# A change to a kernel

A Trainium2 kernel in Tile. Each change is traced through the code before it is run; then its result is given, and at the end why.

## The inputs

From the reference program:

~~~python
D_MODEL = 1024
BATCH = 1
SEQ = 256
DEPTH = 1
GLA_HEADS = 4
GLA_DK = 128
GLA_DV = 128
GLA_RANK = 16
GLA_TAU = 16.0
GLA_CHUNK = 16
DIL_PATTERNS = ((128, 1), (512, 4), (2048, 16))
DIL_GROUPS = 3
DIL_HEADS = 4
DIL_DH = 128
DIL_BLOCK = 128
N_GROUPS = 4
EXPERTS_PER_GROUP = 8
N_EXPERTS = N_GROUPS * EXPERTS_PER_GROUP
TOP_K = 2
D_EXPERT = 512
MOE_BLOCK = 128
EPS = 1e-6
GLA_QK_W = GLA_HEADS * GLA_DK
GLA_V_W = GLA_HEADS * GLA_DV
DIL_W = DIL_HEADS * DIL_DH
SPLIT_SIZES = (GLA_QK_W, GLA_QK_W, GLA_V_W, GLA_V_W, GLA_RANK) + (DIL_W,) * (3 * DIL_GROUPS)
IN_COLS = sum(SPLIT_SIZES)
SPLIT_POINTS = tuple(int(v) for v in np.cumsum(SPLIT_SIZES)[:-1])
ALIBI_SLOPES = tuple(2.0 ** (-8.0 * (i + 1) / (DIL_GROUPS * DIL_HEADS)) for i in range(DIL_GROUPS * DIL_HEADS))
DEPTH_2 = 2
HEAD_DIM = 64
A_HEADS = D_MODEL // 256
B_HEADS = D_MODEL // 256
C_HEADS = D_MODEL // 128
A_WIDTH = A_HEADS * HEAD_DIM
B_WIDTH = B_HEADS * HEAD_DIM
C_WIDTH = C_HEADS * HEAD_DIM
def setup_inputs(seed=0):
    out = dict(first_inputs(seed))
    for name, value in second_inputs(seed + 1).items():
        if name != "x":
            out[name + "_2"] = value
    return out
def setup_inputs(seed=0):
    import zlib
    import numpy as np
    out = dict(_drawn_inputs(seed))
    spreads = {}
    factors = {'dil_k_norm_g': 4.219,
     'b_branch_gate': 4.479,
     'b_router_group': 8.0,
     'rw_k_k_2': 4.023,
     'router_b_2': 2.765}
    for name, (base, spread) in spreads.items():
        noise = np.random.default_rng([zlib.crc32(name.encode()), seed]).standard_normal(out[name].shape)
        drawn = base * np.exp(spread * noise) if base else spread * noise
        out[name] = jnp.asarray(drawn.astype(out[name].dtype))
    for name, factor in factors.items():
        out[name] = (out[name] * factor).astype(out[name].dtype)
    return out
~~~

## The kernel

This version passes the check below. Parts that the changes do not touch are left out, as marked.

~~~python
# ... lines 1 to 4 stand in the diff
F32 = mybir.dt.float32
F32R = mybir.dt.float32r
I32 = mybir.dt.int32
U32 = mybir.dt.uint32
AF = mybir.ActivationFunctionType
ALU = mybir.AluOpType
# ... lines 11 to 21 stand in the diff
            0.0014147585956379771, 0.00027438195552130044, 5.3213433420751244e-05, 1.0320288310677279e-05)
def _consts():
    f = np.float32
    i = np.arange(128)
    r, c = i[:, None], i[None, :]
    cst = {}
    cst["ident"] = (r == c).astype(f)
    cst["ones"] = np.ones((128, 128), f)
    cst["bones"] = (r // 64 == c // 64).astype(f)
    c0, cst = cst, {}
# ... lines 32 to 38 left out
    for t in range(2):
        m = []
        for window, d in DIL:
# ... lines 42 to 44 left out
            m.append(np.where(ok, -dist.astype(f), f(NEG)))
        cst[f"dm{t}"] = np.concatenate(m, 1).astype(f)
# ... lines 47 to 50 left out
    c1, cst = cst, {}
# ... lines 52 to 76 left out
    return c0, c1, cst
def _pack(d):
    off, o = {}, 0
    for k, v in d.items():
        off[k] = (o, v.shape[1])
        o += v.shape[1]
    return np.ascontiguousarray(np.concatenate([np.asarray(v, np.float32) for v in d.values()], 1)), off
def _fm(v):
    return np.ascontiguousarray(np.asarray(v).reshape(-1, 128).T)
def _kt(w, kc):
    c = w.shape[1]
    return w.reshape(kc, 128, c).transpose(1, 0, 2).reshape(128, kc * c)
def prep(I):
    I = {k: np.asarray(v) for k, v in I.items()}
    A = {}
    A["x"] = I["x"][0].T.reshape(8, 128, S)
    c0, c1, c2 = _consts()
    A["c0"], o0 = _pack(c0)
    A["c1"], o1 = _pack(c1)
# ... lines 96 to 98 left out
    pv["bbg"] = _fm(I["b_branch_gate"])
    pv["glag"] = _fm(I["gla_out_norm_g"])
# ... lines 101 to 113 left out
    sm1 = {"lr": _kt(w[:, 2048:2064], 8),
           "wr": _kt(np.concatenate([I["w_router_group"][0], I["w_router_expert"][0]], 1), 8),
           "wr2": _kt(I["router_w_2"][0], 8)}
    A["sm1"], osm1 = _pack(sm1)
    A["a2"] = np.concatenate([I["w_gla_a2"][0], I["b_gla_a"]], 0)
    A["wgv"] = _kt(w[:, 1024:1536], 8)
    A["wgh"] = np.stack([_kt(np.concatenate([w[:, o + 128 * h:o + 128 * h + 128] for o in (512, 0, 1536)], 1), 8)
                         for h in range(4)])
    A["wdh"] = np.stack([_kt(np.concatenate([w[:, 2064 + 1536 * g + 512 * j + 128 * h:][:, :128] for g in range(3)], 1), 8)
# ... lines 123 to 126 left out
    A["wb1"] = np.stack(ws)
# ... lines 128 to 136 left out
    for l in range(2):
# ... lines 138 to 141 left out
        kc, vc, ks, vs, kw, vw = [cb + 512 + 128 * j + b(128) for j in range(6)]
        wz.append(np.stack([_kt(w[:, idx], 8) for idx in (
            rb + b(512), rb + 512 + b(512), q, np.concatenate([kc, vc, ks, kw]),
            np.concatenate([vs, vw, 256 + b(256)]))]))
        wz5.append(_kt(w[:, np.concatenate([b(256), cb + 1280 + b(24)])], 8))
        cw = [I[n][l].reshape(2, 16, 64, 128).transpose(0, 2, 1, 3).reshape(128, 2048)
              for n in ("nsa_kc_w1_2", "nsa_vc_w1_2")]
        wc.append(np.concatenate(cw, 1))
        orows = np.concatenate([b(512), 512 + qperm])
        w = I["w_out_2"][l][orows]
        wo.append(np.stack([_kt(w[:, c:c + 512], 8) for c in (0, 512)]))
        w = I["ple_gate_w_2"][l]
        wpg.append(np.stack([_kt(w[:, c:c + 512], 8) for c in (0, 512)]))
        wpp.append(_kt(I["ple_proj_w_2"][l], 2))
# ... lines 156 to 160 left out
        sm2.append(a)
    for n, v in (("wz", wz), ("wz5", wz5), ("wc", wc), ("wo", wo), ("wpg", wpg), ("wpp", wpp), ("sm2", sm2)):
        A[n] = np.stack(v)
# ... lines 164 to 174 left out
    A = {k: np.ascontiguousarray(v) for k, v in A.items()}
    return A, dict(c0=o0, c1=o1, c2=o2, pv=opv, rows=orow, sm1=osm1, sm2=osm2)
class Bank:
    def __init__(self, k, t):
        self.k, self.t, self.q = k, t, set()
    def mm(self, out, lhsT, rhs, q=(0, 4), stop=True, **kw):
        qs = set(range(*q))
        new = not (qs & self.q)
        assert new or qs <= self.q
        self.q |= qs
        return self.k.nc.tensor.matmul(out, lhsT, rhs, start=new, stop=stop, skip_group_check=True, **kw)
    def tr(self, out, in_, ident):
        return self.k.nc.tensor.transpose(out, in_, ident)
# ... lines 188 to 193 left out
class Stream:
    def __init__(self, k, plan, base):
        self.k, self.plan, self.i, self.issued, self.tiles = k, plan, 0, 0, []
        self.pools, self.free, self.phase, self.last = [base], [RING], None, None
    def widen(self, pool, n, phase):
        self.pools.append(pool)
        self.free.append(n)
        self.phase = phase
        self.fill()
    def narrow(self):
        self.pools.pop()
        self.free.pop()
        self.last = None
    def fill(self):
        while self.issued < len(self.plan):
# ... lines 209 to 215 left out
            self.k.nc.sync.dma_start(t[:, :src.shape[-1]], src)
            self.tiles.append((j, t))
            self.issued += 1
    def get(self):
        if self.last is not None:
            self.free[self.last] += 1
        self.fill()
        self.last, t = self.tiles[self.i]
        self.tiles[self.i] = None
        self.i += 1
        return t
class Kern:
# ... lines 228 to 233 stand in the diff
        if func in (AF.Ln, AF.Exp):
            if self.actset != "le":
                self.nc.scalar.preload_act_table_set("natural_log_exp_and_others")
                self.actset = "le"
        elif func not in (AF.Square, AF.Copy, AF.Abs):
            self.actset = None
        return self.nc.scalar.activation(out, in_, func, **kw)
    def cp(self, out, in_):
        self.nc.scalar.copy(out, in_)
    def vec(self, name, j=0):
        o, n = self.off["pv"][name]
        return self.pv[:, o + j:o + j + 1]
    def row(self, name):
        o, n = self.off["rows"][name]
        return self.rows[:, o:o + n]
    def cst(self, name):
        which = next(w for w in ("c0", "c1", "c2") if name in self.off[w])
        o, n = self.off[which][name]
        return getattr(self, which)[:, o:o + n]
    def rstd(self, src, n, scale, eps, mul=1.0):
        nc = self.nc
        y = self.tmp.tile([128, 512], F32, name="rsy")[:, :n]
        t = self.tmp.tile([128, 512], F32, name="rst")[:, :n]
        nc.vector.tensor_scalar(src, src, scale, eps, op0=ALU.mult, op1=ALU.add)
        self.act(y, src, AF.Ln)
        self.act(y, y, AF.Exp, scale=-0.5)
        nc.vector.tensor_mul(t, y, y)
        nc.vector.tensor_mul(t, t, src)
        nc.vector.tensor_scalar(t, t, -0.5 * mul, 1.5 * mul, op0=ALU.mult, op1=ALU.add)
        nc.vector.tensor_mul(y, y, t)
        return y
    def hilo(self, h, l, src):
        self.nc.scalar.copy(h, src)
        self.nc.vector.tensor_sub(l, src, h.bitcast(F32))
    def norm(self, pool, x, g, raw=False):
        nc = self.nc
        b = self.bank()
        for k in range(8):
            sq = self.tmp.tile([128, S], F32, name="sq")
            self.act(sq, x[:, k], AF.Square)
            b.mm(b.t[:, :S], self.cst("ones"), sq)
        r = self.rstd(b.t[:, :S], S, 1.0 / D, 1e-6)
        if raw:
            h = pool.tile([128, 8, S], F32, name="hraw")
        else:
            hh = pool.tile([128, 8, S], F32R, name="hh")
            hl = pool.tile([128, 8, S], F32R, name="hl")
        for k in range(8):
            t = h[:, k] if raw else self.tmp.tile([128, S], F32, name="sq")
            nc.vector.scalar_tensor_tensor(t, x[:, k], self.vec(g, k), r, op0=ALU.mult, op1=ALU.mult)
            if not raw:
                self.hilo(hh[:, k], hl[:, k], t)
        return h if raw else (hh, hl)
    def wsplit(self, w, c0, n):
        h = self.wsp.tile([128, 1024], F32R, name="wh")
        l = self.wsp.tile([128, 1024], F32R, name="wl")
        self.hilo(h[:, :n], l[:, :n], w[:, c0:c0 + n])
        return h, l
    def weights(self, kc, ncol):
        per = max(1, 1024 // ncol)
        for half in range(2):
            w = self.W.get()
            for k0 in range(0, kc // 2, per):
                m = min(per, kc // 2 - k0)
                wh, wl = self.wsplit(w, k0 * ncol, m * ncol)
# ... lines 299 to 304 stand in the diff
        banks = [self.bank() for _ in range((nt + 1) // 2)]
        for k, wh, wl in self.weights(kc, ncol):
            for n in range(nt):
                s = slice(n * 128, n * 128 + 128)
                b = banks[n // 2]
                o = b.t[:, (n % 2) * S:(n % 2 + 1) * S]
# ... lines 311 to 316 stand in the diff
    def dense_tm(self, h, evict, kc=8, ncol=512):
        hh, hl = h
        banks = [self.bank() for _ in range(2)]
        for k, wh, wl in self.weights(kc, ncol):
            for t in range(2):
                ts = slice(128 * t, 128 * t + 128)
                o = banks[t].t[:, :ncol]
# ... lines 324 to 329 stand in the diff
        for j in range(2):
            def ev(n, p, j=j):
                o = x[:, 4 * j + n:4 * j + n + 2]
                self.nc.vector.tensor_add(o, p, o)
            self.dense_fm(h, ev)
    def plan(self):
        A, p = self.A, []
        half = lambda ap: [ap[:, i * (ap.shape[-1] // 2):(i + 1) * (ap.shape[-1] // 2)] for i in range(2)]
        for ph in self.phases:
            l = int(ph[-1]) if ph[-1].isdigit() else 0
            q = []
            if ph == "b1":
                q += [A["wgv"]] + [A["wgh"][i] for i in range(4)] + [A["wb1"][i] for i in range(2)]
                q += [A["wdh"][i] for i in range(12)] + [A["wb1"][i] for i in range(2, 8)]
            if ph == "moe1":
                for g in range(8):
                    q += [A["wgu"][8 * g + k] for k in range(8)] + [A["wdn"][4 * g + k] for k in range(4)]
            if ph == f"mix{l}":
                q += [A["wz"][l, i] for i in range(5)] + [A["wz5"][l], A["wc"][l]] + [A["wo"][l, i] for i in range(2)]
            if ph == "ffn0":
                for j in range(11):
                    q.append(A["f13"][j])
                    if j % 2 or j == 10:
                        q.append(A["f2"][:, (j // 2) * 4096:min((j // 2 + 1) * 4096, 22528)])
            if ph == f"ple{l}":
                q += [A["wpp"][l]] + [A["wpg"][l, i] for i in range(2)]
            p += [(ph, h) for ap in q for h in half(ap)]
            if ph == "ffn1":
# ... lines 358 to 361 left out
    def run(self):
        tc, nc, A = self.tc, self.nc, self.A
        with ExitStack() as ctx:
            pool = lambda name, bufs=1, **kw: ctx.enter_context(tc.tile_pool(name=name, bufs=bufs, **kw))
            self.keep = pool("keep")
            ring = pool("ring", RING)
            self.tmp = pool("tmp", 2)
# ... lines 369 to 372 left out
            for n in ("pv", "c0", "sm1"):
                setattr(self, n, self.keep.tile(list(A[n].shape), F32, name=n))
                nc.sync.dma_start(getattr(self, n), A[n])
            o, n = self.off["rows"]["brg"][0], 44
# ... lines 377 to 381 left out
            for ph in self.phases:
                l = int(ph[-1]) if ph[-1].isdigit() else 0
                wide, wsp = WIDE[ph]
                with ExitStack() as c:
                    if wide:
                        self.W.widen(c.enter_context(tc.tile_pool(name="ring" + ph, bufs=wide)), wide, ph)
                    self.wsp = c.enter_context(tc.tile_pool(name="wsp", bufs=wsp))
                    if ph == "b1":
                        self.block1(x)
                    elif ph == "moe1":
                        self.moe1(x)
# ... lines 393 to 395 left out
                        self.moe2(x) if l else self.ffn(x)
                    elif ph.startswith("ple"):
                        self.ple(l, x)
                    else:
                        self.final(x)
                if wide:
                    self.W.narrow()
            for k in range(8):
                nc.sync.dma_start(self.out[k], x[:, k])
# ... lines 405 to 499 stand in the diff
                b.tr(b.t[:, t * 128:t * 128 + 128], kin[:, t * 128:t * 128 + 128], ident)
            self.cp(ktm, b.t[:, :S].rearrange("p (t c) -> p t c", t=2))
            b = self.bank()
            for t in range(2):
# ... lines 504 to 509 stand in the diff
                ps = slice(32 * c, 32 * c + 32)
                kv = self.bank()
                kv.mm(kv.t[:, :128], ktm[ps, t], gv[ps, t, hs], tile_position=(32 * c, 0))
                T = work.tile([128, 128], F32, name="T", bufs=7)
                if n == 0:
                    self.cp(T, kv.t[:, :128])
                else:
# ... lines 517 to 589 stand in the diff
        oh = pool.tile([128, 2, n], F32, name=tag + "o")
        m2 = pool.tile([128, 2, 1], F32, name=tag + "n")
        bc = lambda a: a.to_broadcast([128, 2, n])
        nc.vector.tensor_reduce(m[:, :, 0], x, axis=AX.X, op=ALU.max)
        nc.vector.tensor_tensor(oh, x, bc(m), op=ALU.is_equal)
        rev = self.cst("rev")[:, :n][:, None, :].to_broadcast([128, 2, n])
        nc.vector.tensor_mul(oh, oh, rev)
        nc.vector.tensor_reduce(m2[:, :, 0], oh, axis=AX.X, op=ALU.max)
        nc.vector.tensor_tensor(oh, oh, bc(m2), op=ALU.is_equal)
        return m, oh
    def top2(self, pool, el, n):
        nc = self.nc
        m1, oh1 = self.first_max(pool, el, n, "t1")
        nc.vector.scalar_tensor_tensor(el, oh1, NEG, el, op0=ALU.mult, op1=ALU.add)
# ... lines 604 to 607 left out
        self.act(w[:, :, 1:2], d, AF.Exp)
        nc.vector.tensor_scalar(d, w[:, :, 1:2], 1.0, None, op0=ALU.add)
        nc.vector.reciprocal(w[:, :, 0:1], d)
        nc.vector.tensor_mul(w[:, :, 1:2], w[:, :, 1:2], w[:, :, 0:1])
        return oh1, oh2, w
    def slots(self, pool, oh1, oh2, w, n):
# ... lines 614 to 618 left out
        for t in range(2):
            nc.vector.tensor_scalar(Wt[:, t], oh1[:, t], w[:, t, 0:1], None, op0=ALU.mult)
            nc.vector.scalar_tensor_tensor(Wt[:, t], oh2[:, t], w[:, t, 1:2], Wt[:, t], op0=ALU.mult, op1=ALU.add)
        b = self.bank()
        for t in range(2):
            o = b.t[:, n * t:n * t + n]
            b.mm(o, self.cst("triu"), At[:, t])
            if t:
                b.mm(o, self.cst("ones"), At[:, 0])
        pv = b.t[:, :2 * n].rearrange("p (t e) -> p t e", t=2)
        nc.vector.scalar_tensor_tensor(ps, pv, 1.0, At, op0=ALU.add, op1=ALU.mult)
        nc.vector.tensor_scalar(ps, ps, -1.0, None, op0=ALU.add)
        return Wt, ps
    def overflow(self, pool, x, xs, rs, wo, fi, n, units, w13, w2):
# ... lines 633 to 636 left out
        with tc.For_i(0, rv, 1):
            b = self.bank()
            for t in range(2):
                b.tr(b.t[:n, 128 * t:128 * t + 128], wo[:, t], self.cst("ident"))
# ... lines 641 to 643 left out
            for t in range(2):
                dg = self.tmp.tile([128, S], F32, name="sq")
                nc.vector.tensor_scalar(dg[:, :128], self.cst("ident"), rs[:, t:t + 1], None, op0=ALU.mult)
                b.mm(b.t[:, 128 * t:128 * t + 128], self.cst("ones"), dg[:, :128])
            for k in range(8):
                nc.vector.tensor_mul(xs[:, k], xs[:, k], b.t[:, :S])
            def first():
                nc.vector.tensor_scalar(ec[:, 0:1], ec[:, 0:1], 4.0, None, op0=ALU.add)
            def unit(i, e):
                nc.vector.scalar_tensor_tensor(ec[:, 1:2], ec[:, 0:1], float(e), self.cst("pidx")[:32],
                                               op0=ALU.add, op1=ALU.is_equal)
                sel = self.wsp.tile([128, 1024], F32, name="wh")
                nc.vector.tensor_scalar(sel[:32, :128], self.cst("ones")[:32], ec[:, 1:2], None, op0=ALU.mult)
                bw = self.bank()
                bw.mm(bw.t[:, :S], sel[:n, :128], wT[:n])
                bg = [self.bank() for _ in range(2)]
                for k in range(0, 8, 2):
# ... lines 661 to 665 left out
                    for kk in range(2):
                        for a in range(2):
                            for c in range(2):
                                bg[a].mm(bg[a].t[:, S * c:S * c + S], wv[:, kk, a, 128 * c:128 * c + 128], xs[:, k + kk])
                t = self.tmp.tile([128, 2, S], F32, name="mt")
                self.act(t, bg[0].t.rearrange("p (c s) -> p c s", c=2), AF.Silu)
                nc.vector.tensor_mul(t, t, bg[1].t.rearrange("p (c s) -> p c s", c=2))
                wb = self.tmp.tile([128, S], F32, name="sq")
                nc.vector.tensor_copy(wb, bw.t[:, :S])
                nc.vector.tensor_tensor(t, t, wb[:, None, :].to_broadcast([128, 2, S]), op=ALU.mult)
                acc = [self.bank() for _ in range(4)]
# ... lines 677 to 688 left out
    def route_in(self, pool, work, x, g, wname, n, b0):
        nc = self.nc
        o, m = self.off["sm1"][wname]
        wr = self.sm1[:, o:o + m].rearrange("p (k c) -> p k c", k=8)
# ... lines 693 to 697 left out
        htm = [work.tile([128, 2, 1024], F32R, name="htm" + c) for c in "hl"]
        bs, bl = self.bank(), self.bank()
        for k in range(8):
            sq = self.tmp.tile([128, S], F32, name="sq")
            self.act(sq, x[:, k], AF.Square)
            nc.vector.tensor_scalar(xs[:, k], x[:, k], self.vec(g, k), None, op0=ALU.mult)
            for t in range(2):
                ts = slice(128 * t, 128 * t + 128)
                bs.mm(bs.t[:, t:t + 1], sq[:, ts], self.cst("ones")[:, 0:1])
                bl.mm(bl.t[:, n * t:n * t + n], xs[:, k, ts], wr[:, k])
        nc.vector.tensor_scalar(ra, bs.t[:, :2], 1.0 / D, 1e-6, op0=ALU.mult, op1=ALU.add)
        self.act(rs, ra, AF.Ln)
        self.act(rs, rs, AF.Exp, scale=-0.5)
        nc.vector.tensor_mul(rt, rs, rs)
        nc.vector.tensor_mul(rt, rt, ra)
        nc.vector.tensor_scalar(rt, rt, -0.5, 1.5, op0=ALU.mult, op1=ALU.add)
        nc.vector.tensor_mul(rs, rs, rt)
        for t in range(2):
            nc.vector.scalar_tensor_tensor(lg[:, t], bl.t[:, n * t:n * t + n], rs[:, t:t + 1], self.br[:, b0:b0 + n],
                                           op0=ALU.mult, op1=ALU.add)
        for t in range(2):
            for k0 in (0, 4):
                b = self.bank()
                for k in range(k0, k0 + 4):
                    b.tr(b.t[:, (k - k0) * 128:(k - k0 + 1) * 128], xs[:, k, 128 * t:128 * t + 128], self.cst("ident"))
                o = slice(k0 * 128, k0 * 128 + 512)
                self.act(htm[0][:, t, o], b.t, AF.Copy, scale=rs[:, t:t + 1])
                nc.vector.scalar_tensor_tensor(htm[1][:, t, o], b.t, rs[:, t:t + 1], htm[0][:, t, o].bitcast(F32),
                                               op0=ALU.mult, op1=ALU.subtract)
        return xs, rs, lg, htm
    def over_flag(self, pool, Wt, ps, n, cap):
# ... lines 729 to 733 left out
        nc.vector.tensor_reduce(cnt, wo, axis=AX.XY, op=ALU.max)
        nc.vector.tensor_mul(wo, wo, Wt)
        b = self.bank()
        b.mm(b.t[0:1, 0:1], cnt, self.cst("ones")[:, 0:1], q=(0, 1))
        nc.vector.tensor_scalar(fi, b.t[0:1, 0:1], 0.0, None, op0=ALU.is_gt)
        return wo, fi
    def moe1(self, x):
        tc, nc = self.tc, self.nc
        ident = self.cst("ident")
        with tc.tile_pool(name="m1", bufs=1) as pool:
            xg = pool.tile([128, 8, 1024], F32, name="xg")
            pw = pool.tile([128, 8, S], F32, name="pw")
            with tc.tile_pool(name="m1r", bufs=1) as work:
# ... lines 747 to 750 left out
                nc.vector.tensor_tensor(gp, lg[:, :, 0:4], gm.to_broadcast([128, 2, 4]), op=ALU.subtract)
                self.act(gp, gp, AF.Exp)
                el = work.tile([128, 2, 4, 8], F32, name="el")
                off = work.tile([128, 2, 4], F32, name="off")
                nc.vector.tensor_scalar(off, goh, -1.0, -NEG, op0=ALU.add, op1=ALU.mult)
                nc.vector.tensor_tensor(el, lg[:, :, 4:36].rearrange("p t (g e) -> p t g e", g=4),
                                        off[:, :, :, None].to_broadcast([128, 2, 4, 8]), op=ALU.add)
                oh1, oh2, w = self.top2(work, el.rearrange("p t g e -> p t (g e)"), 32)
                nc.vector.tensor_reduce(gs[:, :, 0], gp, axis=AX.X, op=ALU.add)
                nc.vector.reciprocal(gs, gs)
# ... lines 761 to 768 left out
                for n in range(2):
                    for k in range(8):
                        b = self.bank()
                        o = slice(512 * n, 512 * n + 512)
# ... lines 773 to 776 left out
                for t in range(2):
                    Pw = work.tile([128, 1024], F32, name="Pw", bufs=2)
                    nc.vector.tensor_tensor(v3(Pw), v3(P[:, t].bitcast(F32)), bc(Wt[:, t]), op=ALU.mult)
                    for g0 in (0, 4):
                        b = self.bank()
                        for g in range(g0, g0 + 4):
                            b.tr(b.t[:, (g - g0) * 128:(g - g0 + 1) * 128], Pw[:, g * 128:g * 128 + 128], ident)
                        self.cp(pw[:, g0:g0 + 4, 128 * t:128 * t + 128], b.t.rearrange("p (g c) -> p g c", g=4))
# ... lines 785 to 794 left out
            with tc.tile_pool(name="m1e", bufs=2) as work:
                for g in range(8):
                    acc = [self.bank() for _ in range(2)]
# ... lines 798 to 832 left out
    def rope(self, pool):
# ... lines 834 to 841 left out
        c1 = 6.28125
# ... lines 843 to 845 left out
        for nm, sh in (("cos", 0.25), ("sin", 0.0)):
# ... lines 847 to 860 left out
    def mix(self, l, x):
        tc, nc, A = self.tc, self.nc, self.A
        with tc.tile_pool(name="mix", bufs=1) as pool:
# ... lines 864 to 867 left out
            y = [[pool.tile([128, 2, S], F32R, name=f"yb{c}") for c in "hl"]]
            h = self.norm(pool, x, f"g_mix{l}")
            with tc.tile_pool(name="rw", bufs=1) as work:
                self.rwkv(work, h, y[0])
            with tc.tile_pool(name="nsa", bufs=1) as work:
                for n, m in (("ya", 2), ("yc", 4)):
                    y.append([work.tile([128, m, S], F32R, name=n + c) for c in "hl"])
# ... lines 875 to 879 left out
    def rwkv(self, work, h, out):
        nc, l = self.nc, self.l
        ident, bones = self.cst("ident"), self.cst("bones")
        V = lambda n, j=0: self.vec(f"{n}{l}", j)
        T = lambda nm, shape=(128, 2, S), dt=F32, **kw: work.tile(list(shape), dt, name=nm, **kw)
        z = T("z", (128, 8, S))
        def shift(n0):
            def ev(n, p):
                for i in range(p.shape[1]):
                    m = n0 + n + i
                    zt = T("zt", (128, S + 1), bufs=2)
                    d = self.tmp.tile([128, S], F32, name="sq")
                    nc.gpsimd.memset(zt[:, 0:1], 0.0)
                    self.cp(zt[:, 1:], p[:, i])
                    nc.vector.tensor_sub(d, zt[:, :S], zt[:, 1:])
                    nc.vector.scalar_tensor_tensor(z[:, m], d, V("rw_mu", m), zt[:, 1:], op0=ALU.mult, op1=ALU.add)
# ... lines 896 to 924 left out
        sq = self.tmp.tile([128, 2, S], F32, name="mt")
# ... lines 926 to 965 left out
        sc = T("sc", (128, 2, 4, 4, 128))
        nc.gpsimd.memset(sc, 0.0)
        rm = self.cst("rmask").bitcast(U32).rearrange("p (a s) -> p a s", a=2)
        for t in range(2):
            for hd in range(4):
                c, hf = divmod(hd, 2)
                hs = slice(64 * hf, 64 * hf + 64)
# ... lines 973 to 993 left out
                    nc.vector.tensor_tensor(M, bc4("ident"), X, op=ALU.subtract)
                    nc.vector.tensor_tensor(MT, LT, bc4("lm1t"), op=ALU.mult)
                    nc.vector.tensor_tensor(MT, bc4("ident"), MT, op=ALU.subtract)
# ... lines 997 to 1006 left out
        st = T("st", (128, 2, 64))
        for t in range(2):
# ... lines 1009 to 1015 left out
            if t:
                for hf in range(2):
                    b = self.bank()
                    hs = slice(64 * hf, 64 * hf + 64)
# ... lines 1020 to 1037 left out
            for c in range(2):
                b = self.bank()
                for hf in range(2):
                    hd = 2 * c + hf
# ... lines 1042 to 1046 left out
                if t:
                    for hf in range(2):
                        b = self.bank()
                        hs = slice(64 * hf, 64 * hf + 64)
# ... lines 1051 to 1054 left out
            if not t:
                dd = T("dd", (128, 2))
                nc.vector.tensor_mul(dd, dec[:, :, 0, 0], dec[:, :, 1, 1])
                for c in range(2):
                    b = self.bank()
                    for hf in range(2):
                        hd = 2 * c + hf
# ... lines 1062 to 1071 left out
        sq = self.tmp.tile([128, 2, S], F32, name="mt")
# ... lines 1073 to 1086 left out
    def nsa(self, work, h, ya, yc):
        nc, l = self.nc, self.l
        ident = self.cst("ident")
        T = lambda nm, shape, dt=F32, **kw: work.tile(list(shape), dt, name=nm, **kw)
# ... lines 1091 to 1094 left out
            t = self.tmp.tile([128, S], F32, name="sq")
# ... lines 1096 to 1104 left out
        kc, kr = T("kc", (128, 2, S)), T("kr", (128, 2, S))
# ... lines 1106 to 1118 left out
        hh, hl = h
        u, gt = T("u", (128, 2, S)), T("gt", (128, 2, 24))
        bu, bg = self.bank(), self.bank()
        for k, wh, wl in self.weights(8, 280):
# ... lines 1123 to 1126 left out
            for t in range(2):
                ts = slice(128 * t, 128 * t + 128)
# ... lines 1129 to 1143 left out
        sq = self.tmp.tile([128, 512], F32, name="mt")
# ... lines 1145 to 1149 left out
        self.act(rs, rs, AF.Exp, scale=-0.5)
# ... lines 1151 to 1164 left out
        for c in range(2):
            b = self.bank()
            for t in range(2):
                for hf in range(2):
                    hd = 2 * c + hf
# ... lines 1170 to 1172 left out
                    b.mm(o, self.cst("ones")[0:1, :64], bs[:, 128 * hd:128 * hd + 128], q=qd, tile_position=(0, 64 * hf))
            t = self.tmp.tile([128, S], F32, name="sq")
# ... lines 1175 to 1219 left out
        sc = 64 ** -0.5
        pm = self.cst("pmask")
        for t in range(2):
            ts = slice(128 * t, 128 * t + 128)
# ... lines 1224 to 1227 left out
            for g in range(2):
                hs = slice(64 * g, 64 * g + 64)
# ... lines 1230 to 1241 left out
            gv = gt[:, t].rearrange("p (h b) -> p h b", h=8)
# ... lines 1243 to 1250 left out
            for c in range(4):
                o = self.bank()
                for g in range(2):
                    hs = slice(64 * g, 64 * g + 64)
                    hd = 4 * g + c
# ... lines 1256 to 1262 left out
                    st = T("st", (128, 2, 3), bufs=2)
# ... lines 1264 to 1272 left out
                    for j in range(m):
                        i, jt = divmod(j, t + 1)
# ... lines 1275 to 1280 left out
                    for j in range(m):
                        i, jt = divmod(j, t + 1)
                        o.mm(ov, vsw[:, jt, 128 * i + 64 * g:128 * i + 64 * g + 64], pT[:, j], q=qd, tile_position=(0, 64 * g))
                self.hilo(yc[0][:, c, ts], yc[1][:, c, ts], o.t[:, :128])
    def ffn(self, x):
        tc, nc = self.tc, self.nc
        with tc.tile_pool(name="ffn", bufs=1) as pool, tc.tile_pool(name="ffnw", bufs=2) as work:
# ... lines 1288 to 1299 left out
            for j in range(11):
# ... lines 1301 to 1303 left out
                def ev(n, p):
                    if n == 0:
                        self.act(t, p, AF.Silu)
                    else:
                        nc.vector.tensor_mul(t, t, p)
                        self.hilo(fh, fl, t)
# ... lines 1310 to 1317 left out
    def ple(self, l, x):
        tc, nc = self.tc, self.nc
        with tc.tile_pool(name="ple", bufs=1) as pool:
# ... lines 1321 to 1327 left out
            for j in range(2):
                def ev(n, q, j=j):
                    t = self.tmp.tile([128, 2, S], F32, name="mt")
                    o = slice(4 * j + n, 4 * j + n + 2)
                    self.act(t, q, AF.Sigmoid)
                    nc.vector.tensor_mul(t, t, pp[:, o])
                    nc.vector.tensor_add(x[:, o], x[:, o], t)
                self.dense_fm(h, ev)
    def moe2(self, x):
        tc, nc = self.tc, self.nc
        ident = self.cst("ident")
        E, R = 8, 4 * CAP2
        with tc.tile_pool(name="m2", bufs=1) as pool:
            xg = [pool.tile([128, 8, R], F32, name=f"xg{c}") for c in range(2)]
            pt = pool.tile([128, 6, S], F32R, name="pt")
            wsl = pool.tile([128, 6], F32, name="wsl")
            with tc.tile_pool(name="m2r", bufs=1) as rt:
# ... lines 1345 to 1382 left out
            with tc.tile_pool(name="m2e", bufs=1) as work:
# ... lines 1384 to 1393 left out
                for c in range(2):
                    for j in range(11):
# ... lines 1396 to 1401 left out
                        ts = []
# ... lines 1403 to 1414 left out
                    for f in range(2):
# ... lines 1416 to 1422 left out
                        for r in range(3):
                            yh, yl = [work.tile([128, 512], F32R, name="y" + n, bufs=4) for n in "hl"]
                            sc = wsl[:, 3 * c + r:3 * c + r + 1]
# ... lines 1426 to 1445 left out
    def final(self, x):
        nc = self.nc
        b = self.bank()
        for k in range(8):
            sq = self.tmp.tile([128, S], F32, name="sq")
# ... lines 1451 to 1456 left out
def kernel(**inputs):
# ... lines 1458 to 1460 left out
    arrays, off = prep(inputs)
    nc = _bacc.Bacc("TRN2", target_bir_lowering=False, num_devices=1)
    A = {n: nc.dram_tensor(n, a.shape, mybir.dt.from_np(a.dtype), kind="ExternalInput").ap() for n, a in arrays.items()}
# ... lines 1464 to 1468 left out
~~~

## The check

Each version is built for the chip and then run in the instruction-level simulator with its race detector on. The run must end, and the outputs must be finite and agree with the reference within bounds. A version can fail by a data race, a semaphore race, a deadlock, NaN or inf, wrong values, a read of memory that it has not written, or a refusal by the build. The simulator fills memory that was never written with NaN and refuses most reads of bytes that still belong to an earlier tile. Tile gives a tile its slot at its first write; tiles of one tag take their slots in the order in which the code first writes them, while other ready work may be reordered; a deadlock over slots is found when the kernel is built. The race detector takes semaphore waits and drains, with what follows from them, as order. Queue order serves between TensorE's matmuls and transposes, except in the row-tile case below; on another engine it does not order a compute instruction's write after an earlier compute instruction's read, whatever the distance. It also counts as data races, when nothing orders them, two engines on one PSUM bank and 32-partition quadrant, reads included; two matmuls from different row tiles of one tiling mode into one bank and quadrant; and two Pool instructions in which different Q7 cores both read or both write the same 16 partitions, the cores being counted from each operand's start partition. A wait on an engine's compute instruction covers its earlier compute instructions. Most reads of SBUF or PSUM bytes last written under another tensor's name are refused, padding included.

## Change 1, to the kernel above

~~~diff
--- before.py
+++ after.py
@@ -1,4 +1,5 @@
 import numpy as np
+from collections import deque
 from contextlib import ExitStack
 import concourse.bass as bass
 from concourse import mybir
@@ -11,11 +12,11 @@
 AX = mybir.AxisListType
 PSUM = bass.MemoryType.PSUM
 D, S = 1024, 256
-RING = 3
+RING = 4
 SLOPES = tuple(2.0 ** (-8.0 * (i + 1) / 12) for i in range(12))
 DIL = ((128, 1), (512, 4), (2048, 16))
 NEG = -1e30
-WIDE = {"b1": (4, 3), "moe1": (8, 1), "mix0": (1, 2), "mix1": (1, 2), "ffn0": (4, 4), "ffn1": (7, 1),
+WIDE = {"b1": (0, 2), "moe1": (8, 1), "mix0": (1, 2), "mix1": (1, 2), "ffn0": (4, 4), "ffn1": (7, 1),
         "ple0": (4, 3), "ple1": (4, 3), "fin": (0, 1)}
 CAP1, CAP2 = 32, 96
 INV_FREQ = (1.0, 0.19394144415855408, 0.037613280117511749, 0.0072947740554809570,
@@ -228,6 +229,7 @@
     def __init__(self, tc, A, off, out, phases):
         self.tc, self.nc, self.A, self.off, self.out, self.phases = tc, tc.nc, A, off, out, phases
         self.actset = None
+        self.bg, self.rate = deque(), 1
     def bank(self):
         return Bank(self, self.psum.tile([128, 512], F32, name="ps"))
     def act(self, out, in_, func, **kw):
@@ -299,6 +301,25 @@
                 for k in range(m):
                     s = slice(k * ncol, (k + 1) * ncol)
                     yield half * (kc // 2) + k0 + k, wh[:, s], wl[:, s]
+    def beside(self, gen, late=False):
+        self.bg.append(gen)
+        if not late:
+            self.step(self.bg.pop())
+    def step(self, gen):
+        try:
+            next(gen)
+            self.bg.append(gen)
+        except StopIteration:
+            pass
+    def tick(self, n=1):
+        for _ in range(min(n, len(self.bg))):
+            self.step(self.bg.popleft())
+    def finish(self, gen):
+        for _ in gen:
+            pass
+    def drain(self):
+        while self.bg:
+            self.tick()
     def dense_fm(self, h, evict, kc=8, ncol=512):
         hh, hl = h
         nt = ncol // 128
@@ -311,6 +332,7 @@
                 b.mm(o, wh[:, s], hh[:, k])
                 b.mm(o, wh[:, s], hl[:, k])
                 b.mm(o, wl[:, s], hh[:, k])
+            self.tick(self.rate)
         for j, b in enumerate(banks):
             m = min(2, nt - 2 * j)
             evict(2 * j, b.t[:, :m * S].rearrange("p (a s) -> p a s", a=m))
@@ -324,6 +346,7 @@
                 banks[t].mm(o, hh[:, k, ts], wh)
                 banks[t].mm(o, hl[:, k, ts], wh)
                 banks[t].mm(o, hh[:, k, ts], wl)
+            self.tick(self.rate)
         for t in range(2):
             evict(t, banks[t].t[:, :ncol])
     def residual(self, h, x):
@@ -405,95 +428,109 @@
     def block1(self, x):
         tc, nc = self.tc, self.nc
         with tc.tile_pool(name="b1", bufs=1) as pool:
+            self.c1 = pool.tile(list(self.A["c1"].shape), F32, name="c1")
+            nc.gpsimd.dma_start(self.c1, self.A["c1"])
+            a2 = pool.tile([17, 512], F32, name="a2")
+            nc.gpsimd.dma_start(a2, self.A["a2"])
             h = self.norm(pool, x, "n1g")
-            self.c1 = pool.tile(list(self.A["c1"].shape), F32, name="c1")
-            nc.sync.dma_start(self.c1, self.A["c1"])
-            ogla = [pool.tile([128, 4, S], F32R, name="og" + c) for c in "hl"]
-            oatt = [pool.tile([128, 4, S], F32R, name="oa" + c) for c in "hl"]
+            og = [pool.tile([128, 4, S], F32R, name="og" + c) for c in "hl"]
+            oa = [pool.tile([128, 4, S], F32R, name="oa" + c) for c in "hl"]
             gates = pool.tile([128, 16, S], F32, name="gates")
-            def branch_gates(js):
-                for j in js:
+            graw = pool.tile([128, 4, S], F32, name="graw")
+            oraw = pool.tile([128, 4, S], F32, name="oraw")
+            with tc.tile_pool(name="att", bufs=2) as work:
+                self.gla(work, h, a2, oraw, graw)
+                self.dilated(work, h, oa)
+                def finish():
+                    self.act(gates[:, 0:8], gates[:, 0:8], AF.Sigmoid)
+                    for c in (slice(0, 2), slice(2, 4)):
+                        t = self.tmp.tile([128, 2, S], F32, name="mt")
+                        self.act(t, graw[:, c], AF.Sigmoid)
+                        nc.vector.tensor_mul(oraw[:, c], oraw[:, c], graw[:, c])
+                        nc.vector.tensor_mul(oraw[:, c], oraw[:, c], t)
+                        self.hilo(og[0][:, c], og[1][:, c], oraw[:, c])
+                        yield
+                for j in range(4):
                     def ev(n, p, j=j):
                         for i in range(2):
                             m = 4 * j + n + i
-                            self.act(gates[:, m], p[:, i], AF.Sigmoid, bias=self.vec("bbg", m))
+                            if j < 2:
+                                nc.vector.tensor_scalar(gates[:, m], p[:, i], self.vec("bbg", m), None, op0=ALU.add)
+                            else:
+                                self.act(gates[:, m], p[:, i], AF.Sigmoid, bias=self.vec("bbg", m))
                     self.dense_fm(h, ev)
-            with tc.tile_pool(name="gla", bufs=2) as work:
-                self.gla(work, h, ogla)
-                branch_gates((0, 1))
-            with tc.tile_pool(name="dil", bufs=2) as work:
-                self.dilated(work, h, oatt)
-                branch_gates((2, 3))
+                    if j == 1:
+                        self.drain()
+                        self.beside(finish())
+                self.drain()
             with tc.tile_pool(name="b1o", bufs=1) as work:
                 mg = work.tile([128, 8, S], F32, name="mg")
                 mh = work.tile([128, 8, S], F32R, name="mh")
                 ml = work.tile([128, 8, S], F32R, name="ml")
-                self.dense_fm(ogla, lambda n, p: nc.vector.tensor_mul(mg[:, n:n + 2], p, gates[:, n:n + 2]),
+                self.dense_fm(og, lambda n, p: nc.vector.tensor_mul(mg[:, n:n + 2], p, gates[:, n:n + 2]),
                               kc=4, ncol=1024)
                 def ev(n, p):
                     t = self.tmp.tile([128, 2, S], F32, name="mt")
                     nc.vector.tensor_mul(t, p, gates[:, 8 + n:10 + n])
                     nc.vector.tensor_add(t, t, mg[:, n:n + 2])
                     self.hilo(mh[:, n:n + 2], ml[:, n:n + 2], t)
-                self.dense_fm(oatt, ev, kc=4, ncol=1024)
+                self.dense_fm(oa, ev, kc=4, ncol=1024)
                 self.residual((mh, ml), x)
-    def gla(self, work, h, out):
+    def gla(self, work, h, a2, oraw, graw):
         nc = self.nc
         hh, hl = h
         ident = self.cst("ident")
-        o, n = self.off["sm1"]["lr"]
-        lr = self.sm1[:, o:o + n].rearrange("p (k c) -> p k c", k=8)
-        lrh = work.tile([128, 8, 16], F32R, name="lrh", bufs=1)
-        lrl = work.tile([128, 8, 16], F32R, name="lrl", bufs=1)
-        self.hilo(lrh, lrl, lr)
-        b = self.bank()
-        for k in range(8):
-            b.mm(b.t[:16, :S], lrh[:, k], hh[:, k], q=(0, 1))
-            b.mm(b.t[:16, :S], lrh[:, k], hl[:, k], q=(0, 1))
-            b.mm(b.t[:16, :S], lrl[:, k], hh[:, k], q=(0, 1))
-        ga = work.tile([17, S], F32, name="ga", bufs=1)
-        nc.vector.memset(ga, 1.0)
-        nc.vector.tensor_copy(ga[:16], b.t[:16, :S])
-        a2 = work.tile([17, 512], F32, name="a2", bufs=1)
-        nc.sync.dma_start(a2, self.A["a2"])
         la = work.tile([128, 2, 512], F32, name="la", bufs=1)
-        for t in range(2):
-            b = self.bank()
-            b.mm(b.t, ga[:, 128 * t:128 * t + 128], a2)
-            ab = work.tile([128, 512], F32, name="ab", bufs=1)
-            self.act(ab, b.t, AF.Abs)
-            self.act(ab, ab, AF.Exp, scale=-1.0)
-            self.act(ab, ab, AF.Ln, bias=1.0)
-            nc.vector.scalar_tensor_tensor(la[:, t], b.t, 0.0, ab, op0=ALU.min, op1=ALU.subtract)
-            nc.vector.tensor_scalar(la[:, t], la[:, t], 1.0 / 16.0, None, op0=ALU.mult)
         gv = work.tile([128, 2, 512], F32, name="gv", bufs=1)
-        self.dense_tm(h, lambda t, p: self.cp(gv[:, t], p))
         gT, gm = self.cst("gT"), self.cst("gmask").bitcast(U32)[:, None, :].to_broadcast([128, 2, 128])
+        sc = 128 ** -0.5
         att = [work.tile([128, 2, 128], F32, name=f"att{i}", bufs=1) for i in range(2)]
         for a in att:
             nc.gpsimd.memset(a, 0.0)
-        sc = 128 ** -0.5
-        for hd in range(4):
+        def log_decay():
+            o, n = self.off["sm1"]["lr"]
+            lr = self.sm1[:, o:o + n].rearrange("p (k c) -> p k c", k=8)
+            lrh = work.tile([128, 8, 16], F32R, name="lrh", bufs=1)
+            lrl = work.tile([128, 8, 16], F32R, name="lrl", bufs=1)
+            self.hilo(lrh, lrl, lr)
+            ga = work.tile([17, S], F32, name="ga", bufs=1)
+            nc.vector.memset(ga, 1.0)
+            yield
+            b = self.bank()
+            for k in range(8):
+                b.mm(b.t[:16, :S], lrh[:, k], hh[:, k], q=(0, 1))
+                b.mm(b.t[:16, :S], lrh[:, k], hl[:, k], q=(0, 1))
+                b.mm(b.t[:16, :S], lrl[:, k], hh[:, k], q=(0, 1))
+            nc.vector.tensor_copy(ga[:16], b.t[:16, :S])
+            yield
+            for t in range(2):
+                b = self.bank()
+                b.mm(b.t, ga[:, 128 * t:128 * t + 128], a2)
+                ab = work.tile([128, 512], F32, name="ab")
+                self.act(ab, b.t, AF.Abs)
+                self.act(ab, ab, AF.Exp, scale=-1.0)
+                self.act(ab, ab, AF.Ln, bias=1.0)
+                nc.vector.scalar_tensor_tensor(la[:, t], b.t, 0.0, ab, op0=ALU.min, op1=ALU.subtract)
+                nc.vector.tensor_scalar(la[:, t], la[:, t], 1.0 / 16.0, None, op0=ALU.mult)
+            yield
+        def before(hd):
+            if not hd:
+                yield from log_decay()
             hs = slice(hd * 128, hd * 128 + 128)
-            eD, eN, eB, kin, qin, qx, sgr = [work.tile([128, S], F32, name=nm)
-                                             for nm in ("eD", "eN", "eB", "kin", "qin", "qx", "sgr")]
+            e = [work.tile([128, S], F32, name=nm) for nm in ("eD", "eN", "eB")]
+            es[hd] = e
             b = self.bank()
             v = b.t.rearrange("p (t a c) -> p t a c", t=2, a=2)
             for t in range(2):
                 b.mm(b.t[:, 256 * t:256 * t + 256], la[:, t, hs], gT[:, :256])
             b.mm(v[:, 1, 1, 0:32], la[:, 0, hs], gT[:, 256:288])
             r2 = lambda a: a.rearrange("p (t c) -> p t c", t=2)
-            self.act(r2(eN), v[:, :, 0], AF.Exp, scale=-1.0)
-            self.act(r2(eD), v[:, :, 0], AF.Exp)
-            self.act(r2(eB), v[:, :, 1], AF.Exp)
-            def ev(n, p):
-                if n == 0:
-                    nc.vector.tensor_mul(kin, p[:, 0], eN)
-                    nc.vector.scalar_tensor_tensor(qin, p[:, 1], sc, eD, op0=ALU.mult, op1=ALU.mult)
-                    nc.vector.scalar_tensor_tensor(qx, p[:, 1], sc, eB, op0=ALU.mult, op1=ALU.mult)
-                else:
-                    self.act(sgr, p[:, 0], AF.Silu)
-            self.dense_fm(h, ev, ncol=384)
+            self.act(r2(e[1]), v[:, :, 0], AF.Exp, scale=-1.0)
+            self.act(r2(e[0]), v[:, :, 0], AF.Exp)
+            self.act(r2(e[2]), v[:, :, 1], AF.Exp)
+            yield
+        def after(hd, kin, qin, qx, eB):
+            hs = slice(hd * 128, hd * 128 + 128)
             b = self.bank()
             ktm = work.tile([128, 2, 128], F32, name="ktm")
             for t in range(2):
@@ -504,6 +541,7 @@
                 ts = slice(128 * t, 128 * t + 128)
                 b.mm(b.t[:, ts], kin[:, ts], qin[:, ts])
             nc.vector.copy_predicated(att[hd % 2], gm, b.t[:, :S].rearrange("p (t c) -> p t c", t=2))
+            yield
             Ts = []
             for n in range(7):
                 t, c = divmod(n, 4)
@@ -517,73 +555,105 @@
                     nc.vector.scalar_tensor_tensor(T, Ts[-1], eB[:, 32 * n + 15:32 * n + 16], kv.t[:, :128],
                                                    op0=ALU.mult, op1=ALU.add)
                 Ts.append(T)
+                if n % 2:
+                    yield
+            yield
             b = self.bank()
             for t in range(2):
                 b.mm(b.t[:, 128 * t:128 * t + 128], gv[:, t, hs], att[hd % 2][:, t])
                 for n in range(4 * t, 4 * t + 4):
                     if n:
                         b.mm(b.t[:, 32 * n:32 * n + 32], Ts[n - 1], qx[:, 32 * n:32 * n + 32])
-            og = work.tile([128, S], F32, name="og")
+            o = oraw[:, hd]
             sq = self.tmp.tile([128, S], F32, name="sq")
-            self.cp(og, b.t[:, :S])
-            self.act(sq, og, AF.Square)
+            self.cp(o, b.t[:, :S])
+            self.act(sq, b.t[:, :S], AF.Square)
+            yield
             b = self.bank()
             b.mm(b.t[:, :S], self.cst("ones"), sq)
             r = self.rstd(b.t[:, :S], S, 1.0 / 128, 1e-6)
-            nc.vector.scalar_tensor_tensor(og, og, self.vec("glag"), r, op0=ALU.mult, op1=ALU.mult)
-            nc.vector.tensor_mul(og, og, sgr)
-            self.hilo(out[0][:, hd], out[1][:, hd], og)
+            nc.vector.scalar_tensor_tensor(o, o, self.vec("glag"), r, op0=ALU.mult, op1=ALU.mult)
+        es = {}
+        pre = before(0)
+        self.beside(pre)
+        self.dense_tm(h, lambda t, p: self.cp(gv[:, t], p))
+        for hd in range(4):
+            self.finish(pre)
+            eD, eN, eB = es[hd]
+            kin, qin, qx = [work.tile([128, S], F32, name=nm) for nm in ("kin", "qin", "qx")]
+            def ev(n, p):
+                if n == 0:
+                    nc.vector.tensor_mul(kin, p[:, 0], eN)
+                    nc.vector.scalar_tensor_tensor(qin, p[:, 1], sc, eD, op0=ALU.mult, op1=ALU.mult)
+                    nc.vector.scalar_tensor_tensor(qx, p[:, 1], sc, eB, op0=ALU.mult, op1=ALU.mult)
+                else:
+                    self.cp(graw[:, hd], p[:, 0])
+            if hd < 3:
+                pre = before(hd + 1)
+                self.beside(pre)
+            self.dense_fm(h, ev, ncol=384)
+            self.beside(after(hd, kin, qin, qx, eB), late=True)
     def dilated(self, work, h, out):
         nc = self.nc
         ident = self.cst("ident")
+        def norm(o, nm, mul, n, p):
+            m = p.shape[1]
+            sq = self.tmp.tile([128, 512], F32, name="mt")[:, :m * S]
+            self.act(sq, p.rearrange("p a s -> p (a s)"), AF.Square)
+            yield
+            b = self.bank()
+            b.mm(b.t[:, :m * S], self.cst("ones"), sq)
+            r = self.rstd(b.t[:, :m * S], m * S, 1.0 / 128, 1e-6, mul)
+            for i in range(m):
+                nc.vector.scalar_tensor_tensor(o[:, n + i], p[:, i], self.vec(nm, n + i),
+                                               r[:, i * S:(i + 1) * S], op0=ALU.mult, op1=ALU.mult)
+        def attend(hd, t, qk, v, deps):
+            for d in deps:
+                yield from d
+            n = 128 * (t + 1)
+            ts = slice(128 * t, 128 * t + 128)
+            dm = self.cst(f"dm{t}")
+            s = work.tile([128, 3, S], F32, name="s")
+            for g in range(3):
+                b = self.bank()
+                b.mm(b.t[:, :n], qk[0][:, g, ts], qk[1][:, g, :n])
+                nc.vector.scalar_tensor_tensor(s[:, g, :n], dm[:, g * n:(g + 1) * n], SLOPES[4 * g + hd],
+                                               b.t[:, :n], op0=ALU.mult, op1=ALU.add)
+            st = work.tile([128, 4], F32, name="st")
+            nc.vector.tensor_reduce(st[:, 0:1], s[:, :, :n], axis=AX.XY, op=ALU.max, negate=True)
+            self.act(s[:, :, :n], s[:, :, :n], AF.Exp, bias=st[:, 0:1], accum_out=st[:, 1:2])
+            nc.vector.reciprocal(st[:, 2:3], st[:, 1:2])
+            nc.vector.tensor_scalar(s[:, :, :n], s[:, :, :n], st[:, 2:3], None, op0=ALU.mult)
+            for _ in range(3):
+                yield
+            nj = 3 * (t + 1)
+            pt = work.tile([128, 6, 128], F32, name="pt")
+            for j0 in range(0, nj, 4):
+                b = self.bank()
+                m = min(4, nj - j0)
+                for j in range(j0, j0 + m):
+                    g, jt = divmod(j, t + 1)
+                    b.tr(b.t[:, (j - j0) * 128:(j - j0 + 1) * 128], s[:, g, jt * 128:jt * 128 + 128], ident)
+                self.cp(pt[:, j0:j0 + m], b.t[:, :m * 128].rearrange("p (j c) -> p j c", j=m))
+                yield
+            o = self.bank()
+            for j in range(nj):
+                g, jt = divmod(j, t + 1)
+                o.mm(o.t[:, :128], v[:, jt, g * 128:g * 128 + 128], pt[:, j])
+            self.hilo(out[0][:, hd, ts], out[1][:, hd, ts], o.t[:, :128])
         for hd in range(4):
-            qk = []
+            qk, deps = [], []
             for nm, mul in (("dqg", 128 ** -0.5), ("dkg", 1.0)):
                 o = work.tile([128, 3, S], F32, name=nm)
                 def ev(n, p):
-                    m = p.shape[1]
-                    sq = self.tmp.tile([128, 512], F32, name="mt")[:, :m * S]
-                    pf = p.rearrange("p a s -> p (a s)")
-                    self.act(sq, pf, AF.Square)
-                    b = self.bank()
-                    b.mm(b.t[:, :m * S], self.cst("ones"), sq)
-                    r = self.rstd(b.t[:, :m * S], m * S, 1.0 / 128, 1e-6, mul)
-                    for i in range(m):
-                        nc.vector.scalar_tensor_tensor(o[:, n + i], p[:, i], self.vec(nm, n + i),
-                                                       r[:, i * S:(i + 1) * S], op0=ALU.mult, op1=ALU.mult)
+                    deps.append(norm(o, nm, mul, n, p))
+                    self.beside(deps[-1])
                 self.dense_fm(h, ev, ncol=384)
                 qk.append(o)
             v = work.tile([128, 2, 384], F32, name="dv")
             self.dense_tm(h, lambda t, p: self.cp(v[:, t], p), ncol=384)
             for t in range(2):
-                n = 128 * (t + 1)
-                ts = slice(128 * t, 128 * t + 128)
-                dm = self.cst(f"dm{t}")
-                s = work.tile([128, 3, S], F32, name="s")
-                for g in range(3):
-                    b = self.bank()
-                    b.mm(b.t[:, :n], qk[0][:, g, ts], qk[1][:, g, :n])
-                    nc.vector.scalar_tensor_tensor(s[:, g, :n], dm[:, g * n:(g + 1) * n], SLOPES[4 * g + hd],
-                                                   b.t[:, :n], op0=ALU.mult, op1=ALU.add)
-                st = work.tile([128, 4], F32, name="st")
-                nc.vector.tensor_reduce(st[:, 0:1], s[:, :, :n], axis=AX.XY, op=ALU.max, negate=True)
-                self.act(s[:, :, :n], s[:, :, :n], AF.Exp, bias=st[:, 0:1], accum_out=st[:, 1:2])
-                nc.vector.reciprocal(st[:, 2:3], st[:, 1:2])
-                nc.vector.tensor_scalar(s[:, :, :n], s[:, :, :n], st[:, 2:3], None, op0=ALU.mult)
-                o = self.bank()
-                nj = 3 * (t + 1)
-                pt = work.tile([128, 6, 128], F32, name="pt")
-                for j0 in range(0, nj, 4):
-                    b = self.bank()
-                    m = min(4, nj - j0)
-                    for j in range(j0, j0 + m):
-                        g, jt = divmod(j, t + 1)
-                        b.tr(b.t[:, (j - j0) * 128:(j - j0 + 1) * 128], s[:, g, jt * 128:jt * 128 + 128], ident)
-                    self.cp(pt[:, j0:j0 + m], b.t[:, :m * 128].rearrange("p (j c) -> p j c", j=m))
-                for j in range(nj):
-                    g, jt = divmod(j, t + 1)
-                    o.mm(o.t[:, :128], v[:, jt, g * 128:g * 128 + 128], pt[:, j])
-                self.hilo(out[0][:, hd, ts], out[1][:, hd, ts], o.t[:, :128])
+                self.beside(attend(hd, t, qk, v, deps), late=True)
     def first_max(self, pool, x, n, tag):
         nc = self.nc
         m = pool.tile([128, 2, 1], F32, name=tag + "m")
~~~

### Trace

1. The hunks in order.
- Import of `deque`.
- `RING` 3 to 4: one more slot in `ring` for every phase. `WIDE["b1"]` (4,3) to (0,2): no `ringb1`, `wsp` bufs 2.
- `self.bg`, `self.rate = 1`; new `beside`, `step`, `tick`, `finish`, `drain`: a round-robin queue of generators.
- `dense_fm`, `dense_tm`: one `tick` per k, so eight per call with `kc=8`.
- `block1`: `c1`, `a2` loaded from the gpsimd queue; new `graw`, `oraw`; pools `gla` and `dil` merged into `att` (bufs 2); gates 0..7 get their Sigmoid later in `finish()`.
- `gla`: generators `log_decay`, `before`, `after`; tags `eD/eN/eB`, `kin/qin/qx`, `ab` (now 2 slots), `sq`, `ps`.
- `dilated`: generators `norm`, `attend`; tags `mt`, `ps`, `s`, `st`, `pt`.

2. Weight order. `plan` lists `wgv`, 4 `wgh`, `wb1[0..1]`, 12 `wdh`, `wb1[2..7]`. The passing code consumes them so: `gla`, `branch_gates((0, 1))`, `dilated`, `branch_gates((2, 3))`. The diff has no hunk in `plan`. `Stream.get` hands out `self.tiles[self.i]` by position alone. The new `block1` runs `gla`, `dilated`, then gates j = 0..3. Counting weights from 0:
- 0..4: `wgv`, `wgh`, consumed by `gla`, as before.
- 5, 6: `wb1[0]`, `wb1[1]` go to q and k of dilated head 0.
- 7..16: `wdh[0..9]` go to dilated calls 2..11, each shifted by two.
- 17, 18: `wdh[10]`, `wdh[11]` go to gates j = 0, 1.
- 19 onward: `wb1[2..7]` meet their old consumers.
The count stays 25, so the stream does not run off its end, but fourteen products use the wrong matrix.

3. Do the widths still fit? A gate weight has 512 columns: a half is 4×512 = 2048 floats. A `wdh` half is 4×384 = 1536. The DMA writes `t[:, :src.shape[-1]]` only. Dilated head 0 with `ncol=384`: `per` = 2, reads `w[:, 0:768]` and `w[:, 768:1536]` of 2048 written columns: in range, wrong numbers. Gate j = 0 with `ncol=512`: `per` = 2, `k0` = 0 reads `w[:, 0:1024]`; `k0` = 2 reads `w[:, 1024:2048]` in `self.hilo(h[:, :n], l[:, :n], w[:, c0:c0 + n])`. The tile holds a half of `wdh[10]`, written to column 1536. Columns 1536..2047 were never written in this tile. The allocation of `t` (lines 209 to 215) is left out; the slice on `t` indicates a tile wider than the source. The four ring slots earlier held `wb1[0..1]` halves of 2048 columns, so those bytes belong to an earlier tile, and the simulator refuses that read. This is certain on every schedule if the build completes.

4. What the build meets first: space. `att` per partition in KiB: `la` 4, `gv` 4, `att0/1` 2, `lrh/lrl` 1, `ga` 1, `ab` 4, `eD/eN/eB` 6, `kin/qin/qx` 6, `ktm` 2, `T` 3.5, `dqg/dkg` 12, `dv` 6, `s` 6, `pt` 6: about 64. The old `gla` and `dil` were about 31 and 30, never together. `b1` gains 4+4+2 = 10. Taking ring slots as 8: ring 7 slots to 4 saves 24, `wsp` 24 to 16 saves 8. Net growth about 33+10−32 = 11. Other phases grow by one ring slot. The pool sizes of `keep`, `c1` and the other phases are left out, so no total can be formed.

5. `gla` by hand. `beside(pre)` runs to the first yield; `dense_tm` ticks 1..3 write `ga[:16]`, `la` and `e0`; tick 4 ends the generator, so `finish(pre)` is empty. For hd 0, `before(1)` takes slot 1 of the `e` tags. After `dense_fm`, `after(0)` is only queued. For hd 1, `finish(pre)` ends `before(1)`, and `beside(before(2))` writes `eB2` at once. With two slots `eB2` needs the release of `eB0`, read in `after(0)` by the `T` recurrence, which is traced later. Does that close a cycle? The chain: `kv` matmuls need `ps` slots after the bank of `before(2)`, which stays held until `eB2` is written. Live banks then: that one, two of `dense_fm`, and those of `after(0)`, which free one by one. The `cp(ktm)` on ScalarE is ready work that Tile may place ahead of the blocked `act`. The `ps` bufs count is left out; `dense_fm(ncol=1024)` holds four banks together, so at least four exist, and one rotating bank suffices. No cycle in the tags `eB`, `ps`.

6. `after` has stages: att, n 0-1, n 2-3, n 4-5, n 6, output, norm: seven steps. In hd 1 the queue is `[after0, before2]`: ticks give after, before (ends), then six after steps, finishing on tick 8. `after(3)` falls into the first dilated `dense_fm`, with `before(3)` already exhausted ahead of it: tick 1 drops it, ticks 2..8 finish `after(3)`. `sq` crosses one yield with no other `sq` tile made in between. `kin2` waits on `after(0)`, fully traced by then. `att[hd % 2]` is read in `after(hd)` before `after(hd+2)` writes it.

7. `dilated`. `norm` takes `o, nm, mul, n, p` as arguments, so no late binding. Its bank `p` stays live into the next dense call: two old banks, two new, one for the sum, five together. `attend` runs `yield from d` on all four `deps`, so q and k are written before the score matmuls. Two `mt` slots hold the two squares; each is freed by its `ones` matmul, which needs only a bank. `attend(t=0)` needs 5 steps and `t=1` needs 6, against 24 ticks per head, so `dqg`, `dkg`, `dv` with two slots turn over. Whether five or more banks exist is in the lines left out.

8. PSUM readers. `cp(o, b.t)` and `act(sq, b.t, Square)` are both ScalarE. In `norm`, ScalarE reads `p` and VectorE reads it after `r`, which descends from `sq`: ordered by data. The gate add reads one PSUM tensor with an SBUF pointer scalar, legal on VectorE. The gpsimd DMAs are float32 to float32 into SBUF.

9. `finish()` in `block1`. It starts after the `drain` at j = 1, when gates 0..7, `oraw` and `graw` are all written; Silu is rebuilt as `graw` times Sigmoid. The ticks of gate j = 2 complete it before `att` closes and before `og` is read. Plain `act` on `gates[:, 0:8]` is in place on written data. This part is sound in itself.

10. Weighing. The mismatch of step 2 is certain. It would end as wrong values, but the read of step 3 comes earlier, at the second `wsplit` of gate j = 0, before any output is compared. The wrong dilated weights stay finite, as q and k are normalised and the softmax subtracts its maximum. Ahead of that lie only possible build faults: SBUF space (step 4) or a slot deadlock (steps 5, 7), neither shown by the printed lines. The forecast is a refused read of ring bytes 1536..2047 that the tile never received.

Verdict before the run: it reads memory that it has not written, or goes out of bounds (chance of passing: 3 in 100).

### Result

The version was refused by the build.

~~~text
ValueError: Not enough space for pool "m1r" with 34.21875 kb per partition, max_allocated=0 in MemoryType.SB. There was 27.21875 kb per partition left
  Pool allocated at kernel.py:816
  line 1536, in kernel: Kern(tc, A, off, out, PHASES).run()
  line 387, in run: with ExitStack() as ctx:
~~~

## Trying a fix

The message says that pool `m1r` needs 34.21875 KiB per partition and 27.21875 were left, 7 short. `RING = 4` adds one slot to a ring that outlives every phase. A slot is likely 2048 floats, 8 KiB: with 8 more, 35.21875 would be left. `moe1` still takes eight extra slots, so it holds 12 where the passing code held 11. Step 4 saw the growth but formed no total. A repair can restore each later phase's total; cutting its `WIDE` count by one keeps the new base slot and the `b1` layout. The same slip stands at `mix0`, `mix1`, `ffn0`, `ffn1`, `ple0` and `ple1`. Step 2's fault also lies ahead: `plan` must list twelve `wdh` before all eight `wb1`.

~~~diff
--- before.py
+++ after.py
@@ -17,6 +17,6 @@
 DIL = ((128, 1), (512, 4), (2048, 16))
 NEG = -1e30
-WIDE = {"b1": (0, 2), "moe1": (8, 1), "mix0": (1, 2), "mix1": (1, 2), "ffn0": (4, 4), "ffn1": (7, 1),
-        "ple0": (4, 3), "ple1": (4, 3), "fin": (0, 1)}
+WIDE = {"b1": (0, 2), "moe1": (7, 1), "mix0": (0, 2), "mix1": (0, 2), "ffn0": (3, 4), "ffn1": (6, 1),
+        "ple0": (3, 3), "ple1": (3, 3), "fin": (0, 1)}
 CAP1, CAP2 = 32, 96
 INV_FREQ = (1.0, 0.19394144415855408, 0.037613280117511749, 0.0072947740554809570,
@@ -363,6 +363,6 @@
             q = []
             if ph == "b1":
-                q += [A["wgv"]] + [A["wgh"][i] for i in range(4)] + [A["wb1"][i] for i in range(2)]
-                q += [A["wdh"][i] for i in range(12)] + [A["wb1"][i] for i in range(2, 8)]
+                q += [A["wgv"]] + [A["wgh"][i] for i in range(4)]
+                q += [A["wdh"][i] for i in range(12)] + [A["wb1"][i] for i in range(8)]
             if ph == "moe1":
                 for g in range(8):
~~~

Each weight-using phase after `b1` again holds as many slots as in the passing code, so `m1r` should fit with about 1 KiB over. The plan now follows `gla`, `dilated`, gates, outputs: 5, 12, 4 and 4 weights. The mix phases skip `widen`, as `b1` already does. Risks are the unseen choice of ring in `fill`, and a slot deadlock among the generators, whose bank count is not printed; both seem smaller than the chance of success. Chance of passing: 80 in 100.

The patched version passed the check.

The run confirms that the pools fit and the outputs agree; the patched version was not run on a chip. The patch cures the space fault. It gives up one `WIDE` slot in each of seven phases, so `mix0` and `mix1` lose their own ring. The slot size was a guess at left-out lines. No run tested the six other `WIDE` entries or the `plan` hunk alone, so the need for each is not proven.

## Why change 1 failed

The rule is that a pool must fit in the SBUF that the pools still open leave free. `run` opens `ring` once and holds it through all phases, so its size counts in phases that the diff does not touch. Before the change, a base ring one slot smaller protected `m1r`.

The weight order has its own rule: `Stream.get` hands out weights by position, so `plan` must list them in the order of use. The failing version broke it, but the build stopped first and that effect was not run.

On a chip. The build refuses this version, so no program exists and nothing reaches a chip.

The trace in hindsight. Step 4 touched the cause and dropped it: "Other phases grow by one ring slot." It summed `b1` only and never tested `moe1`, the widest entry of `WIDE`. Its conclusion "so no total can be formed" was too strong: the printed lines allow a lower bound for `moe1`, if the slot size is taken as 8 KiB.

Taking 8 KiB per slot as step 4 did, printed or implied shapes give: `ring` 32, `ringmoe1` 64, `wsp` 8, `xg` 32, `pw` 8, `tmp` 14, `x` 8, `xs` 8, `htm` 16, `Pw` 8, `P` 8. That is 206 KiB before `c0`, `sm1` and `pv`; the three printed constants of `c0` alone add 1.5 and the columns of `sm1` about 1.9, which makes about 209. The Trainium skill, "SBUF — State Buffer", gives about 208 KiB usable. Step 10 should have ranked a refusal first.

Four corrections:
- Step 4: the old `gla` pool sums to about 37.5 KiB, not 31, and the listed `att` tiles sum to 63.5, so `b1` grows by about 4, not 11.
- Step 5: `before(1)` already ends on tick 1 of the `dense_fm` of hd 0, so `finish(pre)` at hd 1 finds it exhausted, which is harmless.
- Step 6: `before(3)` leaves the queue during hd 2, so `after(3)` ends on tick 7, which is harmless.
- Step 10: "ring bytes 1536..2047" are float32 columns, as step 3 has them, so bytes 6144..8191.

Step 2's mismatch is real in the code, and the patched version no longer has it.

To carry over. When a change raises the slot count of a pool that stays open across all phases, add up SBUF for the fullest phase, including phases that the diff does not touch. A lower bound from partial shapes that already reaches about 208 KiB ranks ahead of any fault met only at run time.
